# A change to a kernel

A Trainium2 kernel in raw Bass. Each change is traced through the code before it is run; then its result is given, and at the end why.

## The inputs

From the reference program:

~~~python
D_MODEL = 1024
BATCH = 1
SEQ = 256
DEPTH = 2
GRID_W = 64
CTX_LEN = 256
N_MIXERS = 2
N_ATTN_LAYERS = (DEPTH + N_MIXERS - 1) // N_MIXERS
N_RET_LAYERS = DEPTH // N_MIXERS
HEAD_DIM = 64
N_HEADS = D_MODEL // HEAD_DIM
N_KV_HEADS = N_HEADS // 4
GQA_GROUP = N_HEADS // N_KV_HEADS
WINDOW = 128
ATTN_BLOCK = 128
ATTN_PROJ = (N_HEADS + 2 * N_KV_HEADS) * HEAD_DIM
RET_HEADS = D_MODEL // 256
RET_QK_DIM = D_MODEL // RET_HEADS
RET_V_DIM = 2 * D_MODEL // RET_HEADS
RET_VWIDTH = 2 * D_MODEL
RET_CHUNK = 128
RET_PROJ = 2 * D_MODEL + 2 * RET_VWIDTH
D_FF = -(-8 * D_MODEL // (3 * 256)) * 256
ROPE_BASE = 10000.0
EPS = 1e-6
NEG_INF = -1e30
CHUNK = 64
WIN_CHUNKS = WINDOW // CHUNK
BAND = (WIN_CHUNKS + 1) * CHUNK
ATTN_WIDTH = D_MODEL // 2
N_Q_HEADS = ATTN_WIDTH // HEAD_DIM
N_KV_HEADS_2 = N_Q_HEADS // 4
KV_WIDTH = N_KV_HEADS_2 * HEAD_DIM
LRU_WIDTH = D_MODEL
LRU_BLOCKS = 16
LRU_BLOCK = LRU_WIDTH // LRU_BLOCKS
CONV_WIDTH = 4
LRU_C = 8.0
N_MEM = 256
def setup_inputs(seed=0):
    out = dict(first_inputs(seed))
    for name, value in second_inputs(seed + 1).items():
        if name != "x":
            out[name + "_2"] = value
    return out
def setup_inputs(seed=0):
    import zlib
    import numpy as np
    out = dict(_drawn_inputs(seed))
    spreads = {}
    factors = {'norm1_g': 6.348,
     'norm2_g': 5.336,
     'attn_q_norm': 8.0,
     'attn_k_norm': 8.0,
     'attn_sink': 8.0,
     'ret_gn_g': 8.0,
     'gate_bias_2': 3.754,
     'attn_sinks_2': 200.0,
     'lru_ba_2': 64.0,
     'lru_bx_2': 200.0,
     'mem_norm_2': 8.0,
     'ffn1_norm_2': 8.0,
     'w_attn_out_2': 12.498,
     'conv_w_2': 7.709,
     'conv_b_2': 64.0,
     'lru_wa_2': 8.0,
     'lru_wx_2': 24.435,
     'lru_lambda_2': 8.0,
     'ffn2_norm_2': 8.0,
     'w_lru_out_2': 2.852}
    for name, (base, spread) in spreads.items():
        noise = np.random.default_rng([zlib.crc32(name.encode()), seed]).standard_normal(out[name].shape)
        drawn = base * np.exp(spread * noise) if base else spread * noise
        out[name] = jnp.asarray(drawn.astype(out[name].dtype))
    for name, factor in factors.items():
        out[name] = (out[name] * factor).astype(out[name].dtype)
    return out
~~~

## The kernel

This version passes the check below. Parts that the changes do not touch are left out, as marked.

~~~python
from contextlib import ExitStack
import numpy as np
import concourse.bass as bass
from concourse import mybir
F32 = mybir.dt.float32
F32R = mybir.dt.float32r
ALU = mybir.AluOpType
ACT = mybir.ActivationFunctionType
P = 128
D = 1024
DC = D // P
S = 256
FF = 2816
FC = FF // P
COLS = 256
KCH = 4
SLOTS = 4
# ... lines 18 to 20 left out
HEADS, HD, GROUP = 16, 64, 4
RH, RQ, RV = 4, 256, 512
WH = 8
MH = 4
# ... lines 25 to 27 left out
def shape_constants():
    tok = np.arange(S)
# ... lines 30 to 60 left out
    at, width = {}, 0
    for name, a in parts.items():
        at[name] = (width, a.shape[1])
        width += a.shape[1]
    return np.concatenate([np.asarray(a, np.float32) for a in parts.values()], axis=1), at
class Job:
    def __init__(self, unit_chunks, ends, iters, acts_from=0):
        self.unit_chunks = unit_chunks
        self.ends = ends
        self.iters = iters
        self.body = len(unit_chunks)
        self.per = len(ends)
        self.unit0 = self.block0 = self.unit_step = self.block_step = self.load0 = 0
        assert self.body % SLOTS == 0 and self.per % 2 == 0
    def unit(self, l, it, p):
        return self.unit0 + p + it * self.body + (l * self.unit_step if self.unit_step else 0)
    def split(self, l, it, p):
        return self.unit(l, it, p) - self.unit0 + self.split0
    def block(self, l, it, b):
        return self.block0 + b + it * self.per + (l * self.block_step if self.block_step else 0)
    def taken(self, l, it, b):
        return self.block(l, it, b) + 3
    def done(self, l=None):
        return self.taken(l, self.iters - 1, self.per - 1)
    def loaded(self, l, it, p):
        return 16 * (self.load0 // SLOTS + p // SLOTS + 1) + it * (16 * self.body // SLOTS) \
            + (l * (16 * self.unit_step // SLOTS) if self.unit_step else 0)
def columns(k_chunks, n):
    per_block = [KCH] * (k_chunks // KCH) + ([k_chunks % KCH] if k_chunks % KCH else [])
    blocks = 2
    while len(per_block) * blocks % SLOTS:
# ... lines 92 to 105 stand in the diff
        "attn_out": columns(4, D), "lru_out": two(D), "mem_out": columns(4, D), "w_out": two(D),
        "gub": two(2 * FF), "dnb": columns(FC, D),
    }
    u = b = 0
    for name in FIRST + SECOND:
        if name == SECOND[0]:
            u2, b2 = u, b
        jobs[name].unit0, jobs[name].block0 = u, b
        u += jobs[name].iters * jobs[name].body
        if name not in ADA:
            b += jobs[name].iters * jobs[name].per
# ... lines 117 to 128 stand in the diff
    JOBS[name].split0 = JOBS[name].unit0 - unsplit_before(name)
    JOBS[name].load0 = JOBS[name].unit0 - ringed_before(name)
def job_before(name):
    order = FIRST + SECOND
    return order[order.index(name) - 1] if name != order[0] else None
LOWS1, LOWS2 = ("rg", "gu1"), ("gua", "gub")
# ... lines 135 to 151 left out
SIDE = ("ada0b", "ada1")
def side_unit(k):
    first = JOBS[SIDE[0]]
# ... lines 155 to 170 stand in the diff
        turns[2 * t] = g
    assert max(turns) < 4 * HEADS
    return turns
SIDE_TURNS = side_turns()
ITEMS0, ITEMS_WIN, ITEMS_MEM = 4 * HEADS, 2 * WH, 2 * MH
PAIRS0, PAIRS_WIN, PAIRS_MEM = HEADS // 2, WH // 2, MH
# ... lines 177 to 191 left out
    first = [5 if n in BOTH else 4 for n in SQUARED1]
# ... lines 193 to 195 left out
def build(nc, a, out, const_at):
    J = JOBS
    st = ExitStack()
    with st:
        def sb(name, shape, dt=F32, on=st):
            return on.enter_context(nc.sbuf_tensor(name, shape, dt))
        def sem(name):
            return st.enter_context(nc.semaphore(name))
        with ExitStack() as on:
            ring = sb("ring", [P, 3 * SLOTS, KCH, COLS], F32, on)
        raw = sb("raw", [P, SLOTS, KCH, COLS])
# ... lines 207 to 214 left out
        mod = sb("mod", [P, 2, 48, 2])
# ... lines 216 to 220 left out
        sel = sb("sel", [P, 32])
        slopes = sb("slopes", [P, WH])
        c_act = sb("c_act", [P, 16])
        std = sb("std", [P, S])
# ... lines 225 to 241 left out
        gstd = sb("gstd", [P, 2])
        def arena(*parts):
            with ExitStack() as on:
# ... lines 245 to 250 stand in the diff
            ("c_pad", [P, DC, 62], F32), ("extra", [P, EXTRA, KCH, COLS], F32))
        (qk, v_tok, k_dup, _, sq_b, sd_b, rot_b, headsum, headback, partner, cos_a, sin_a) = arena(
            ("qk", [P, 10, 2 * S], F32), ("v_tok", [P, 4, 256], F32), ("k_dup", [P, 4, 2 * S], F32),
# ... lines 254 to 274 left out
        ahead, behind, since = tabs[:, 0], tabs[:, 1], tabs[:, 2]
# ... lines 276 to 285 left out
        acc = st.enter_context(nc.psum_tensor("acc", [P, 2, 2, 512], F32))
        wk = st.enter_context(nc.psum_tensor("wk", [P, 4, 512], F32))
        sc_ps = [wk[:, 0], wk[:, 1]]
        pt_ps = [wk[:, 2], acc[:, 0, 1]]
        o_ps = [wk[:, 3], acc[:, 1, 1]]
        ro_ps = [[wk[:, 2], wk[:, 3]], [acc[:, 1, 0], acc[:, 1, 1]]]
        lru_ps = [acc[:, 0], acc[:, 1], wk[:, 0:2], wk[:, 2:4]]
# ... lines 293 to 299 stand in the diff
        acc_free = sem("acc_free")
        x_done = sem("x_done")
        in_x, in_c, in_m = sem("in_x"), sem("in_c"), sem("in_m")
# ... lines 303 to 309 left out
        ada_taken, ada_sum, mod_ok, gain_ok = sem("ada_taken"), sem("ada_sum"), sem("mod_ok"), sem("gain_ok")
# ... lines 311 to 317 left out
        s_ok, m_raw, m_ok, p_ok, den_ok, rec_ok, pn_ok, t_ok, pt_ok = [sem(k) for k in (
            "s_ok", "m_raw", "m_ok", "p_ok", "den_ok", "rec_ok", "pn_ok", "t_ok", "pt_ok")]
        o_ok, o_hi_ok, o_done = sem("o_ok"), sem("o_hi_ok"), sem("o_done")
# ... lines 321 to 336 left out
        fin_t, stored = sem("fin_t"), sem("stored")
        fin_y, fin_sum, fin_std, fin_rec = sem("fin_y"), sem("fin_sum"), sem("fin_std"), sem("fin_rec")
        fin_ok = [sem("fin_ok_0"), sem("fin_ok_1")]
# ... lines 340 to 351 stand in the diff
        def chunks(w, k0, nk):
            return w[k0 * P:(k0 + nk) * P, :].rearrange("(k p) n -> p k n", p=P)
        def heads_first():
# ... lines 355 to 413 left out
        fin_ps = [[wk[:, 0], wk[:, 1]], [wk[:, 2], wk[:, 3]]]
        fin_rows = xT[:, :, S:2 * S]
        block = st.enter_context(nc.Block())
        @block.sync
        def _(sp):
            def stream(name, src, l=None):
# ... lines 420 to 426 stand in the diff
                            sp.wait_ge(units_used, job.unit(l, it, p) + 1)
                        elif held and name in ADA:
                            sp.wait_ge(lo_done, J[held].split(l, J[held].iters - 1, J[held].body - SLOTS + p) + SLOTS + 1)
                        elif held:
                            sp.wait_ge(lo_done, job.split(l, it, p) + 1)
                        s = src(l, it, p)
                        slot = raw[:, p % SLOTS]
                        dst = slot[:, 0:s.shape[1], :] if s.shape[2] == COLS else \
                            slot[:, 0:2, :].rearrange("p k n -> p (k n)").rearrange("p (c j) -> p c j", j=64)
                        sp.dma_start(dst, s).then_inc(load[p % SLOTS], 16)
                before = job_before(name)
                if job.iters == 1:
                    one(0)
                elif before is None or (before in ADA) != (name in ADA):
                    one(0, before)
                    with sp.Fori(1, job.iters) as it:
                        one(it)
                else:
                    with sp.Fori(0, job.iters) as it:
                        one(it)
            def plain(w, k_chunks, col0=0, n=None):
                per = -(-k_chunks // KCH)
                n = n or w.shape[-1]
                def src(l, it, p):
                    m = w if l is None else w[l]
                    b, u = divmod(p, per)
                    blocks = 2
                    while per * blocks % SLOTS:
                        blocks += 2
                    k0 = u * KCH
                    view = chunks(m, k0, min(KCH, k_chunks - k0))[:, :, col0:col0 + n]
                    wide = view[:, :, bass.ts(it, blocks * COLS)]
                    return wide[:, :, b * COLS:(b + 1) * COLS]
                return src
            def wide(w, col0, n):
                def src(l, it, p):
                    m = w if l is None else w[l]
                    u, b = divmod(p, 2)
                    return chunks(m, u * KCH, KCH)[:, :, col0:col0 + n][:, :, bass.ts(it, 2 * COLS)][:, :, b * COLS:(b + 1) * COLS]
# ... lines 466 to 480 stand in the diff
                    m = (gate, up)[b] if l is None else (gate, up)[b][l]
                    return chunks(m, u * KCH, KCH)[:, :, bass.ts(it, COLS)]
                return src
            sp.dma_start(ident[:, :], const("ident")).then_inc(in_prm0, 16)
            sp.dma_start(prm_rows[0:96, 0, :], a["ada_b"].rearrange("l (r f) -> (l r) f", f=P)).then_inc(in_prm0, 16)
            sp.dma_start(prm_rows[96:104, 0, :], a["c"].rearrange("l (r f) -> (l r) f", f=P)).then_inc(in_prm0, 16)
            sp.dma_start(prm_rows[104:112, 0, :], a["c_ctx"].rearrange("(r f) -> r f", f=P)).then_inc(in_prm0, 16)
            sp.dma_start(prm_rows[112:128, 0, :], a["norm1_g"].rearrange("l (r f) -> (l r) f", f=P)).then_inc(in_prm0, 16)
            first_units = plain(a["ada_w"][0], DC, 0, 2 * D)
            for k in range(4 * SLOTS):
                sp.dma_start(first_unit(k), first_units(None, k // SLOTS, k % SLOTS)).then_inc(ada_load[k], 16)
            wqkv = a["attn_w_qkv"][0]
# ... lines 493 to 503 stand in the diff
            stream("rq", plain(wr, DC, 0, D))
            stream("rk", plain(wr, DC, D, D))
            stream("rv", wide(wr, 2 * D, 2 * D))
            stream("rg", plain(wr, DC, 4 * D, 2 * D))
            stream("rwo", plain(a["ret_w_o"][0], 16))
# ... lines 509 to 535 left out
            for r in range(2):
                sp.wait_ge(fin_ok[r], 2)
                sp.dma_start(out[0, r * P:(r + 1) * P, :], rows[:, r * D:(r + 1) * D]).then_inc(stored, 16)
            sp.wait_ge(stored, 32)
        @block.gpsimd
        def _(pool):
            def tokens(dst, src, s):
                for r in range(2):
                    pool.dma_start(dst[:, r * D:(r + 1) * D], src[0, r * P:(r + 1) * P, :]).then_inc(s, 16)
# ... lines 545 to 547 left out
            pool.dma_start(sel[:, :], const("sel")).then_inc(in_ones, 16)
            for l in range(LAYERS2):
                at = 0
                for name, n in (("gate_bias_2", 24), ("conv_w_2", 32), ("ffn1_norm_2", 8), ("mix_norm_2", 8), ("conv_b_2", 8),
                                ("lru_ba_2", 8), ("lru_bx_2", 8), ("lru_lambda_2", 8), ("mem_norm_2", 8), ("ffn2_norm_2", 8)):
                    src = a[name][l].rearrange("w (r f) -> (w r) f", f=P) if name == "conv_w_2" else \
                        a[name][l].rearrange("(r f) -> r f", f=P)
                    pool.dma_start(prm_rows[at:at + n, 1 + l, :], src).then_inc(in_prm, 16)
# ... lines 556 to 588 left out
            pool.wait_ge(acc_free, J["dn0"].done())
# ... lines 590 to 605 left out
            for l in range(LAYERS2):
# ... lines 607 to 609 left out
                first, _, _ = attn_base("second", l)
                for h in range(WH):
# ... lines 612 to 616 left out
                    if h >= 4:
                        pool.wait_ge(m_raw, first + 4 * ((h - 4) // 2) + 4)
# ... lines 619 to 628 left out
        def _(pe):
            def unit_ready(job, l, it, p):
                pe.wait_ge(lo_done, job.split(l, it, p) + SLOTS + 1)
# ... lines 632 to 638 stand in the diff
                    for p in range(start, job.body):
                        b, u = divmod(p, per)
                        if u == 0 and free and isinstance(it, int) and it == 0:
                            pe.wait_ge(acc_free, free[b])
                        elif u == 0:
                            slot_free(job, l, it, b)
                        if needs:
                            pe.wait_ge(*needs(u, b))
# ... lines 647 to 660 left out
                        else:
                            t = tok if not callable(tok) else tok(b)
                            for cb in range(2):
                                o = acc[:, b % 2, cb, 0:t.stop - t.start] if merged is None else acc[:, b % 2, cb, :]
                                for k in range(nk):
# ... lines 666 to 668 left out
                                    if scaled is not None and isinstance(it, int) and cb == 0 and b == 0 and kk % 2 == 0:
                                        pe.wait_ge(y_ok_c, scaled + kk // 2 + 1)
# ... lines 671 to 681 left out
                        mm.then_inc(units_used, 1)
# ... lines 683 to 686 left out
                if isinstance(normed, tuple):
                    slot_free(job, l, 0, 0)
                    for half in range(2):
                        t = slice(half * S, half * S + S)
                        for p in range(per):
                            if not half:
                                unit_ready(job, l, 0, p)
                            for cb in range(2):
                                for k in range(KCH):
                                    if cb == 0:
                                        pe.wait_ge(h_ok, normed[half] + p * KCH + k + 1)
# ... lines 698 to 702 left out
                            if half:
                                mm.then_inc(units_used, 1)
                    one(0, per)
                    with pe.Fori(1, job.iters) as it:
                        one(it)
# ... lines 708 to 713 stand in the diff
                    with pe.Fori(1, job.iters) as it:
                        one(it)
                elif job.iters == 1:
                    one(0)
                elif free:
# ... lines 719 to 724 left out
            def wide_product(name, l, it, tiles, banks, free):
                job = J[name]
                for u in range(2):
                    unit_ready(job, l, it, 2 * u + 1)
                    for n, r in enumerate(tiles):
                        if u == 0 and free[n]:
                            pe.wait_ge(acc_free, free[n])
# ... lines 732 to 736 left out
                    mm.then_inc(units_used, 2)
            def rv_product():
                job = J["rv"]
                for it in range(job.iters):
                    if it == 0:
                        free = [job.block(None, 0, 0) + 1, None, job.block(None, 0, 1) + 1, None]
                    elif it == 1:
                        free = [None] * 4
                    else:
                        free = [job.taken(None, it - 2, 0), None, job.taken(None, it - 2, 1), None]
                    wide_product("rv", None, it, range(4), rv_ps[it % 2], free)
            def modulation(landed, u, row, bank, first):
# ... lines 749 to 751 left out
                mm.then_inc(units_used, 1)
            def first_modulation(n):
                pe.wait_ge(ada_load[n], 16)
                modulation(first_unit(n), n % 2, n // 2 * 2, side_bank(1), n == 0)
            def side_modulation(k):
                g = group_of(k)
# ... lines 758 to 771 stand in the diff
                pe.wait_ge(both_ok, pooled_both(name, 2))
                for half in range(2):
                    t = slice(half * S, half * S + S)
                    pe.wait_ge(sqb_ok, squared_before(name, None) + 4 + half)
                    for n, src in enumerate((sq_total[:, t], act_buf[:, 0, t], act_buf[:, 1, t])):
# ... lines 777 to 784 left out
            def norm(n, half, l=None):
                pe.wait_ge(sq_ok, n + 1 if l is None else 3 + l)
                src, dst = normed_in(n, half), norm_sums(n, half)
# ... lines 788 to 790 left out
            def turn_in(src, s, banks):
                pe.wait_ge(s, 32)
                for g in range(4):
# ... lines 794 to 797 left out
                    dst = banks[g].rearrange("p (c t) -> p c t", c=2)
# ... lines 799 to 803 left out
            def attention(which, blocks, l=None, beside=None, turns={}):
                first, pair0, _ = attn_base(which, l)
                again = which != "first"
                steps = 2 * len(blocks)
                for s in attn_steps(blocks):
                    if s < steps:
                        gs, _ = blocks[s // 2]
                        if s or again:
                            pe.wait_ge(m_raw, first + 2 * s)
# ... lines 813 to 818 left out
                    if 0 <= t < steps:
                        gs, _ = blocks[t // 2]
                        for n, G in enumerate(gs):
# ... lines 822 to 825 left out
                            for c in range(G["nk"] // P):
                                mm = pe.transpose(pt_ps[n][:, c * P:(c + 1) * P], G["probs"][:, j % PROBS, c * P:(c + 1) * P], ident[:, :])
                            if j in turns:
# ... lines 829 to 835 stand in the diff
                        gs, _ = blocks[q]
                        pe.wait_ge(pt_ok, first + 4 * q + 4)
                        for G in gs:
                            if G["pair"] >= 2 or again:
                                pe.wait_ge(o_done, pair0 + G["pair"] - 1)
                        tiles = gs[0]["nk"] // P
                        for c in range(tiles):
                            for n, G in enumerate(gs):
# ... lines 844 to 851 stand in the diff
            def turn_parameters(dst, tiles):
                for t in tiles:
                    n = (P, CUR, CUR, PRM3)[t]
                    mm = pe.transpose(dst[:, t * P:t * P + n], prm_rows[0:n, t, :], ident[0:n, 0:n])
# ... lines 856 to 868 left out
            norm(0, 0)
            modulation_units(2)
            pe.wait_ge(x_done, X_START)
# ... lines 872 to 878 stand in the diff
            pe.wait_ge(mod_ok, 1)
            turn_parameters(wk[:, 0], range(1, 4))
            pe.wait_ge(prm_ok, 3)
            def head_sums(cs):
                pe.wait_ge(in_attn, 96)
                for c in cs:
                    pe.wait_ge(hsq, c + 1)
                    pe.matmul(wk[0:20, 0, :], headsum[:, c, :], sq_b[:, c % 2, :], start=(c == 0), stop=(c == 9)).then_inc(hss, 1)
# ... lines 887 to 890 left out
            for c in range(11):
                if c < 10:
                    if c >= 2:
                        pe.wait_ge(hn, c - 1)
                    pe.matmul(wk[:, 1 + c % 2, :], headback[:, HEAD_ORDER[c], :], sd_b[:, 0, :], start=True, stop=True).then_inc(hback, 1)
# ... lines 896 to 900 left out
                    pe.matmul(part_ps[b % 2][:, 0:S], partner[:, :], qk[:, HEAD_ORDER[b], 0:S], start=True, stop=True).then_inc(hperm, 1)
                beside_first(c - 11)
            pe.wait_ge(hqk, 10)
# ... lines 904 to 911 stand in the diff
            rv_product()
            product("rg", merged=h_all, free=[J["rv"].taken(None, 2, 0), J["rv"].taken(None, 2, 1)])
            def scores(h):
                pe.wait_ge(rope_ok, 8)
                pe.wait_ge(acc_free, J["rv"].done())
# ... lines 917 to 924 left out
            def values(h):
                pe.wait_ge(acc_free, J["rv"].done())
                pe.wait_ge(rp_ok, 2 * h + 2)
                if h == 1:
                    pe.wait_ge(acc_free, J["rg"].done())
# ... lines 930 to 936 left out
            def turn_y(h):
                if h:
                    pe.wait_ge(z_ok, h)
                else:
                    pe.wait_ge(acc_free, J["rg"].done())
# ... lines 942 to 959 left out
            for l in range(LAYERS2):
# ... lines 961 to 1003 left out
                def recurrence_out(i):
# ... lines 1005 to 1019 left out
                    if quarter == 3:
                        mm.then_inc(units_used, 1)
                recurrence_out(-1)
                attention("second", heads_second(), l, recurrence_out)
                _, pair0, _ = attn_base("second", l)
# ... lines 1025 to 1048 left out
            token_sums([sq_of[:, 1, 0, :], sq_of[:, 1, 1, :]], False, True).then_inc(fin_sum, 1)
            turn_rows(range(6, 8))
        @block.scalar
        def _(act):
# ... lines 1053 to 1059 stand in the diff
                act.wait_ge(zero_ok, 1 + l)
                src = raw[:, p, 0:2, :].rearrange("p k n -> p (k n)").rearrange("p (c j) -> p c j", j=64)
                dst = w_diag[:, p - 2, 0].rearrange("p (c j) -> p c j", j=P)
                act.copy(dst[0:64, :, 0:64], src[0:64])
                act.copy(dst[64:128, :, 64:128], src[64:128]).then_inc(hi_done, 1)
            def block_done(job, l, it, b):
                act.wait_ge(units_used, job.unit(l, it, job.ends[b]) + SLOTS + 1)
# ... lines 1067 to 1088 left out
            def rest(name, evac, l=None, table=None, between=(), first=LAG):
                job, late = J[name], evac[1] if isinstance(evac, tuple) else None
# ... lines 1091 to 1130 left out
            def deviations(n, half, shift=None, split_out=True, layer=0, between=None, then=None):
                t = slice(half * S, half * S + S)
                src = normed_in(n, half)
# ... lines 1134 to 1160 left out
            def pair_high(n, shift, layer=0, between=None, beside=None):
                for half in range(2):
                    if half and between:
                        between()
                    for c in range(DC):
                        act.wait_ge(nf_ok, (n + half) * 8 + c + 1)
                        act.activation(h_hi[:, c, half * S:half * S + S], normed_in(n + half, half)[:, c, :], ACT.Identity,
                                       bias=mod[:, layer, shift * 8 + c, half:half + 1]).then_inc(nh_ok, 1)
# ... lines 1169 to 1187 left out
            def attention(which, blocks, l=None, beside=None, turns={}):
# ... lines 1189 to 1191 left out
                for s in attn_steps(blocks):
# ... lines 1193 to 1195 left out
                    if s < steps:
                        gs, _ = blocks[s // 2]
# ... lines 1198 to 1208 left out
                    if 0 <= t < steps:
                        gs, _ = blocks[t // 2]
                        q, r = divmod(t, 2)
                        for n, G in enumerate(gs):
                            j = 2 * t + n
                            tiles = G["nk"] // P
                            act.wait_ge(t_ok, first + j + 1)
                            if q >= 2 or again:
# ... lines 1217 to 1223 stand in the diff
                    q = block_at(s, H_LAG, blocks)
                    if q is not None:
                        for _, o, hi, _ in blocks[q][1]:
# ... lines 1227 to 1233 stand in the diff
            def scaled_high(name, n, gain_col):
                def evac(l, it, b):
                    k = it * J[name].per + b
                    act.wait_ge(acc_free, J[name].taken(l, it, b))
                    if gain_col is not None:
# ... lines 1239 to 1246 left out
            def q0(l, it, b):
                act.copy(qk[:, bass.ts(it, 4), :][:, 2 * b:2 * b + 2, :], acc[:, b % 2]).then_inc(acc_free, 1)
            def kv0(l, it, b):
                if b == 0:
                    act.copy(qk[:, 8:10, :], acc[:, 0]).then_inc(acc_free, 1)
# ... lines 1252 to 1254 left out
            def gate_up(name, T, n0):
                def evac(l, it, b):
# ... lines 1257 to 1261 left out
                    else:
                        act.wait_ge(acc_free, J[name].taken(l, it, 1))
                        act.copy(hid_hi[:, bass.ts(it, 2), :], act_buf[:]).then_inc(hid_hi_ok, 1)
                return evac
            def gate_up_merged(name, n0, scaled):
                buf, up = act_buf[:, :, 0:S], act_buf[:, :, S:2 * S]
                def evac(l, it, b):
                    n = n0 + it + (l * 22 if l is not None else 0)
                    if b == 0:
                        act.wait_ge(hid_ok, n)
                        act.copy(buf, acc[:, 0, :, S:2 * S]).then_inc(low_ok, 1)
                    else:
                        act.copy(up, acc[:, 1, :, S:2 * S]).then_inc(low_ok, 1)
# ... lines 1275 to 1279 left out
                def late(l, it):
                    n = n0 + it + (l * 22 if l is not None else 0)
                    act.wait_ge(gm_ok, n - 10)
                    act.copy(hid_hi[:, bass.ts(it, 2), 0:S], buf).then_inc(hid_hi_ok, 1)
# ... lines 1284 to 1295 left out
            def rv(l, it, b):
                act.wait_ge(rope_ok, 8)
                src = (acc[:, 0], acc[:, 1], wk[:, 0:2], wk[:, 2:4])[2 * (it % 2) + b]
                act.copy(r_v[:, 2 * b:2 * b + 2, it * 2 * COLS:(it + 1) * 2 * COLS], src).then_inc(acc_free, 1)
            def rg(l, it, b):
                dst = lambda: r_g[:, bass.ts(it, 4), :][:, 2 * b:2 * b + 2, :]
                act.copy(dst(), acc[:, b % 2, :, S:2 * S]).then_inc(low_ok, 1)
                act.wait_ge(acc_free, J["rg"].taken(l, it, b))
                dst = dst()
# ... lines 1305 to 1319 left out
            def kvlru(l, it, b):
                if b == 0:
                    act.copy(v_T[:], acc[:, 0, 0, 0:S]).then_inc(acc_free, 1)
# ... lines 1323 to 1327 left out
                else:
                    dst, bias = (R, BA) if b < 4 else (GI, BX)
# ... lines 1330 to 1334 left out
            def q_e(l, it, b):
                act.copy(q_2[:, 2 * b:2 * b + 2, :], acc[:, b, :, 0:S]).then_inc(acc_free, 1)
            def cq_e(l, it, b):
                act.copy(cq_2[:, 2 * b:2 * b + 2, :], acc[:, b, :, 0:S]).then_inc(acc_free, 1)
            def mem_out(l, it, b):
                act.wait_ge(mg_ok, 1 + b + l * 4)
                act.copy(h_hi[:, 2 * b:2 * b + 2, S:2 * S], gates[:, 2 * b:2 * b + 2, :]).then_inc(mgh_ok, 1)
# ... lines 1342 to 1345 left out
            act.copy(c_pad[:, :, 30:32], c_act[:].rearrange("p (w k) -> p k w", w=2)).then_inc(c_wide_ok, 1)
# ... lines 1347 to 1355 left out
            for c in range(10):
                if c == 8:
                    tail("kv0", kv0)
                act.wait_ge(acc_free, J["kv0"].taken(None, 0, 0) if c >= 8 else J["q0"].done())
# ... lines 1360 to 1364 left out
            act.activation(sd_b[0:20, 0, :], wk[0:20, 0, :], ACT.Sqrt, bias=eps[0:20, 0:1], scale=1.0 / HD).then_inc(hstd, 1)
            act.preload_act_table(ACT.Exp)
            for i in range(-SIDE_START - 1, 0):
                beside_first(i)
                c = {-7: 0, -5: 1}.get(i)
                if c is not None:
                    act.wait_ge(hqk, c + 1)
                    for g in range(2):
                        for half in range(2):
                            act.copy(k_dup[64 * half:64 * half + 64, 2 * c + g, :], qk[64 * g:64 * g + 64, 8 + c, :]).then_inc(kd_ok, 1)
# ... lines 1375 to 1388 stand in the diff
            pair_deviations(4, 0, 1, lambda: step("rq", None, None, 0, 3))
            rest("rq", rope(0, False), first=4)
            head("rk", None, "rq", rope(0, False))
            rest("rk", rope(4, True))
            head("rv", None, "rk", rope(4, True))
# ... lines 1394 to 1405 left out
            def z_high(h):
                act.wait_ge(z_ok, h + 1)
                act.copy(z_hi[:, 4 * h:4 * h + 4, :], act_buf[:].rearrange("p a (b t) -> p (a b) t", b=2)).then_inc(zh_ok, 1)
# ... lines 1409 to 1515 left out
        def _(dve):
            def split(job, l, it, p):
                s, nk = p % SLOTS, job.unit_chunks[p]
                dve.wait_ge(hi_done, job.split(l, it, p) + 1)
                dve.tensor_tensor(w_lo[:, s, 0:nk, :], raw[:, s, 0:nk, :], w_hi[:, s, 0:nk, :], ALU.subtract).then_inc(lo_done, 1)
            def split_diag(job, l, p):
                src = raw[:, p, 0:2, :].rearrange("p k n -> p (k n)").rearrange("p (c j) -> p c j", j=64)
# ... lines 1523 to 1550 left out
            def rest(name, evac, l=None, between=(), first=LAG):
                job, late = J[name], evac[1] if isinstance(evac, tuple) else None
# ... lines 1553 to 1617 left out
            def attention(which, blocks, l=None, beside=None):
                first, pair0, _ = attn_base(which, l)
                again = which != "first"
                steps = 2 * len(blocks)
                for s in attn_steps(blocks):
                    if s < steps:
                        gs, _ = blocks[s // 2]
# ... lines 1625 to 1645 left out
                    if 0 <= t < steps:
                        gs, _ = blocks[t // 2]
# ... lines 1648 to 1725 left out
            def residual2_last(name, factor, bpi):
                plain = residual2_merged(name, factor, bpi, None, None)
# ... lines 1728 to 1735 left out
            def gate_up_merged(name, n0, scaled):
# ... lines 1737 to 1751 left out
                def late(l, it):
# ... lines 1753 to 1798 left out
            def modulations(n, layer, src, c0, c1):
                dve.tensor_tensor(mod[:, layer, c0:c1, :], src, prm[:, 0, 48 * layer + c0:48 * layer + c1].unsqueeze(2)
                                  .broadcast_to((P, c1 - c0, 2)), ALU.add).then_inc(mod_ok, 1)
                dve.wait_ge(mod_ok, n)
                for k, norm_g in ((0, prm[:, 0, NORM1 + 8 * layer:NORM1 + 8 * layer + 8]), (1, prm[:, 3, NORM2 + 8 * layer:NORM2 + 8 * layer + 8])):
                    if c0 <= 8 + 24 * k < c1:
                        dve.scalar_tensor_tensor(gain[:, layer, k], mod[:, layer, 8 + 24 * k:16 + 24 * k, :], 1.0,
                                                 norm_g.unsqueeze(2).broadcast_to((P, DC, 2)), ALU.add, ALU.mult).then_inc(gain_ok, 1)
                dve.wait_ge(gain_ok, (1, 2, 4)[n - 1])
# ... lines 1808 to 1835 left out
            dve.tensor_copy(prm[:, 3, 0:PRM3], wk[:, 0, 3 * P:3 * P + PRM3]).then_inc(prm_ok, 1)
# ... lines 1837 to 1885 left out
            lam = soft[:, 8:24].rearrange("p (l n) -> p l n", l=2)
            dve.tensor_scalar(lam_s[:, :, 0, :], lam, -8.0, None, ALU.mult)
            chained(dve.tensor_scalar(lam_s[:, :, 1, :], lam, -16.0, None, ALU.mult))
# ... lines 1889 to 1900 stand in the diff
            dve.wait_ge(in_rope, 32)
            rest("rq", rope(0, r_q), first=4)
            head("rk", None, "rq", rope(0, r_q))
            rest("rk", rope(4, r_k))
            head("rv", None, "rk", rope(4, r_k))
# ... lines 1906 to 1925 left out
            rg = add_high("rg", four(r_g))
# ... lines 1927 to 1982 left out
            for l in range(LAYERS2):
# ... lines 1984 to 2008 left out
                def conv(g, w):
                    if w == 0:
                        dve.wait_ge(acc_free, J["xr"].taken(l, g, 1))
                    for i in range(4):
                        c, before = 4 * g + i, 16 * g + 4 * (w - 1) + i + 1 + l * 32
                        src, tap = XR[:, c, 1 + w:1 + w + S], cur[:, CONV_W + 8 * w + c:CONV_W + 8 * w + c + 1]
# ... lines 2015 to 2119 left out
        data = table if name == "shape_constants" else np.ascontiguousarray(inputs[name])
# ... lines 2121 to 2126 left out
~~~

## The check

Each version is built for the chip and then run in the instruction-level simulator with its race detector on. The run must end, and the outputs must be finite and agree with the reference within bounds. A version can fail by a data race, a semaphore race, a deadlock, NaN or inf, wrong values, a read of memory that it has not written, or a refusal by the build. The simulator fills memory that was never written with NaN and refuses most reads of bytes that still belong to an earlier tile.

## Change 1, to the kernel above

~~~diff
--- before.py
+++ after.py
@@ -92,14 +92,14 @@
         blocks += 2
     units = per_block * blocks
     return Job(units, [len(per_block) * (b + 1) - 1 for b in range(blocks)], n // COLS // blocks)
-FIRST = ["ada0a", "q0", "kv0", "ada0b", "ada1", "wo0", "gu0", "dn0", "rq", "rk", "rv", "rg", "rwo", "gu1", "dn1"]
+FIRST = ["ada0a", "q0", "kv0", "ada0b", "ada1", "wo0", "ada1b", "gu0", "dn0", "rq", "rk", "rv", "rg", "rwo", "gu1", "dn1"]
 SECOND = ["gua", "dna", "memk", "memv", "xr", "yr", "q", "kvlru", "gates", "cq", "lru_out", "attn_out",
           "mem_out", "w_out", "gub", "dnb"]
 def plan():
     two = lambda n: columns(DC, n)
     jobs = {
         "ada0a": two(2 * D), "ada0b": two(4 * D), "q0": two(D), "kv0": two(512), "wo0": two(D), "gu0": two(2 * FF), "dn0": columns(FC, D),
-        "ada1": two(6 * D), "rq": two(D), "rk": two(D), "rv": Job([KCH] * 4, [3, 3], 4), "rg": two(2 * D), "rwo": columns(16, D),
+        "ada1": two(4 * D), "ada1b": two(2 * D), "rq": two(D), "rk": two(D), "rv": Job([KCH] * 4, [3, 3], 4), "rg": two(2 * D), "rwo": columns(16, D),
         "gu1": two(2 * FF), "dn1": columns(FC, D),
         "gua": two(2 * FF), "dna": columns(FC, D), "memk": two(512), "memv": Job([KCH] * 4, [3, 3], 1), "xr": two(D), "yr": two(D),
         "gates": two(3 * D), "kvlru": Job([4, 4, 2, 2], [1, 1, 2, 2, 3, 3], 1), "q": two(512), "cq": two(512),
@@ -117,12 +117,13 @@
     for name in SECOND:
         jobs[name].unit_step, jobs[name].block_step = u - u2, b - b2
     return jobs
-ADA = ("ada0a", "ada0b", "ada1")
+ADA = ("ada0a", "ada0b", "ada1", "ada1b")
 JOBS = plan()
 def unsplit_before(name):
     return sum(J.iters * J.body for n, J in JOBS.items() if n in ADA and J.unit0 < JOBS[name].unit0)
 EXTRA = 5
-RING = EXTRA + 3 * SLOTS
+RING = 3 * SLOTS
+TAIL, LATE = 60, 64
 def ringed_before(name):
     return sum(J.iters * J.body for n, J in JOBS.items() if n in ADA and J.unit0 < JOBS[name].unit0)
 for name in JOBS:
@@ -155,16 +156,27 @@
     name = SIDE[0] if k < first.body * first.iters else SIDE[1]
     k -= 0 if name == SIDE[0] else first.body * first.iters
     return name, k // JOBS[name].body, k % JOBS[name].body
-SIDE_UNITS = sum(JOBS[n].body * JOBS[n].iters for n in SIDE)
+SIDE_UNITS = sum(JOBS[n].body * JOBS[n].iters for n in SIDE + ("ada1b",))
 SIDE_START = 10
 def side_step(k):
-    return k * 9 // 10 - SIDE_START
-SIDE_GROUPS = [(0, 32), (32, 64), (64, 80)]
+    return k * 12 // 10 - SIDE_START
+def side_place(k):
+    if k < EXTRA or TAIL <= k < LATE:
+        return "extra", k % TAIL
+    if k >= LATE:
+        return ("late", k - LATE) if k < LATE + 15 else ("extra", EXTRA - 1)
+    return "ring", (k - EXTRA) % RING
+def side_landing(k):
+    where = lambda j: side_place(j)[1] + (EXTRA if side_place(j)[0] == "ring" else 0)
+    n = where(k)
+    return n, 16 * ((n < 4 * SLOTS) + sum(where(j) == n for j in range(k + 1)))
+SIDE_GROUPS = [(0, 32), (32, 56), (56, 80)]
 def group_of(k):
     return [g for g, (k0, k1) in enumerate(SIDE_GROUPS) if k0 <= k < k1][0]
 def side_turns():
     turns = {}
-    for g, (_, k1) in enumerate(SIDE_GROUPS):
+    for g, (_, k1) in enumerate(SIDE_GROUPS[:2]):
+        k1 = min(k1, TAIL)
         t = -(-side_step(k1 - 1) // 2)
         while t % 4 < 2:
             t += 1
@@ -245,6 +257,7 @@
                 return [sb(n, s, d, on) for n, s, d in parts]
         hid_all = arena(("hid_all", [P, 2, FC, 2 * S], F32R))[0]
         hid_hi, hid_lo = hid_all[:, 0], hid_all[:, 1]
+        late = arena(("late", [P, 15, KCH, COLS], F32))[0]
         nf, nf_c, rows_c, prm_rows, ada_in, _, ada_s, c_pad, extra = arena(
             ("nf", [P, DC, S], F32), ("nf_c", [P, DC, S], F32), ("rows_c", [P, 2 * D], F32), ("prm_rows", [P, 4, P], F32),
             ("ada_in", [P, 2 * SLOTS, KCH, COLS], F32), ("ada_skip", [P, 592], F32), ("ada_s", [P, 4, COLS], F32),
@@ -293,7 +306,7 @@
         rv_ps = [[acc[:, n // 2, n % 2] for n in range(4)], [wk[:, n] for n in range(4)]]
         ry_ps = [[acc[:, 0, 0], acc[:, 0, 1]]] * (RH - 1) + [[wk[:, 0], wk[:, 1]]]
         load = [sem(f"load{k}") for k in range(SLOTS)]
-        ada_load = [sem(f"ada_load{k}") for k in range(RING)]
+        ada_load = [sem(f"ada_load{k}") for k in range(4 * SLOTS + 1)]
         hi_done = sem("hi_done")
         lo_done = sem("lo_done")
         units_used = sem("units_used")
@@ -340,12 +353,10 @@
         def first_unit(k):
             return ring[:, SLOTS + k] if k < 2 * SLOTS else ada_in[:, k - 2 * SLOTS]
         def side_slot(k):
-            n = k % RING
-            return extra[:, n] if n < EXTRA else ring[:, n - EXTRA]
-        def side_landed(k):
-            return 16 * (k // RING + 1 + (k % RING < 4 * SLOTS))
+            tile, n = side_place(k)
+            return {"extra": extra, "ring": ring, "late": late}[tile][:, n]
         def side_bank(g):
-            return acc[:, g % 2, 0, 0:COLS]
+            return wk[:, 1, 0:COLS] if g == 2 else acc[:, g, 0, 0:COLS]
         def const(name):
             o, n = const_at[name]
             return a["shape_constants"][:, o:o + n]
@@ -420,7 +431,7 @@
                 job = J[name]
                 def one(it, after=name):
                     for p in range(job.body):
-                        held = after if p < SLOTS else name
+                        held = after if p < SLOTS and name != "gu0" else name
                         if held in ADA and name == "q0":
                             held = None
                         if held in ADA:
@@ -466,15 +477,34 @@
                 return src
             def side_stream(src):
                 kv, first = J["kv0"], J[SIDE[0]].unit0
-                for k in range(EXTRA, SIDE_UNITS):
+                for k in range(EXTRA, LATE):
                     name, it, p = side_unit(k)
-                    if k < EXTRA + SLOTS:
-                        sp.wait_ge(lo_done, kv.split(None, kv.iters - 1, k - EXTRA) + SLOTS + 1)
-                    elif k < RING:
-                        sp.wait_ge(units_used, kv.unit(None, kv.iters - 1, (k - EXTRA) % SLOTS) + SLOTS + 1)
+                    tile, n = side_place(k)
+                    if tile == "extra":
+                        sp.wait_ge(units_used, first + n + SLOTS + 1)
+                    elif k < EXTRA + SLOTS:
+                        sp.wait_ge(lo_done, kv.split(None, kv.iters - 1, n) + SLOTS + 1)
+                    elif k < EXTRA + RING:
+                        sp.wait_ge(units_used, kv.unit(None, kv.iters - 1, n % SLOTS) + SLOTS + 1)
                     else:
                         sp.wait_ge(units_used, first + k - RING + SLOTS + 1)
-                    sp.dma_start(side_slot(k), src[name](None, it, p)).then_inc(ada_load[k % RING], 16)
+                    load_side(src, k)
+            def load_side(src, k):
+                name, it, p = side_unit(k)
+                sp.dma_start(side_slot(k), src[name](None, it, p)).then_inc(ada_load[side_landing(k)[0]], 16)
+            def beside_wo0(src, side):
+                job = J["wo0"]
+                for n in range(job.body * job.iters):
+                    if n < SLOTS:
+                        sp.wait_ge(units_used, J[SIDE[0]].unit0 + TAIL + SLOTS)
+                    else:
+                        sp.wait_ge(lo_done, job.split(None, 0, n) + 1)
+                    sp.dma_start(raw[:, n % SLOTS], src(None, n // job.body, n % job.body)).then_inc(load[n % SLOTS], 16)
+                    if n >= SLOTS:
+                        if n == SLOTS:
+                            sp.wait_ge(o_done, PAIRS0)
+                        for k in range(LATE + 4 * (n - SLOTS), min(LATE + 4 * (n - SLOTS) + 4, SIDE_UNITS)):
+                            load_side(side, k)
             def gate_up(gate, up):
                 def src(l, it, p):
                     b, u = divmod(p, 2)
@@ -493,11 +523,10 @@
             stream("q0", plain(wqkv, DC, 0, D))
             side = {"ada0b": plain(a["ada_w"][0], DC, 2 * D, 4 * D), "ada1": plain(a["ada_w"][1], DC)}
             for k in range(EXTRA):
-                name, it, p = side_unit(k)
-                sp.dma_start(side_slot(k), side[name](None, it, p)).then_inc(ada_load[k], 16)
+                load_side(side, k)
             stream("kv0", plain(wqkv, DC, D, 512))
             side_stream(side)
-            stream("wo0", plain(a["attn_w_o"][0], DC))
+            beside_wo0(plain(a["attn_w_o"][0], DC), side)
             stream("gu0", gate_up(a["ffn_w_in"][0][:, 0:FF], a["ffn_w_in"][0][:, FF:2 * FF]))
             stream("dn0", plain(a["ffn_w_out"][0], FC))
             wr = a["ret_w_qkvg"][0]
@@ -632,7 +661,8 @@
             def slot_free(job, l, it, b):
                 pe.wait_ge(acc_free, job.block(l, it, b) + 1)
             def product(name, l=None, hi=h_hi, lo=h_lo, tok=slice(0, S), rows_of=None, needs=None, normed=None, squared=False,
-                        after=None, scaled=None, sums=None, merged=None, free=None):
+                        after=None, scaled=None, sums=None, merged=None, free=None,
+                        sums_after=None):
                 job = J[name]
                 per = job.body // job.per
                 def one(it, start=0):
@@ -708,6 +738,8 @@
                 elif squared:
                     for it in range(job.iters):
                         one(it)
+                    if sums_after:
+                        sums_after()
                     both_sums(name) if name in BOTH else pooled_sum(name)
                 elif sums:
                     one(0)
@@ -758,14 +790,15 @@
                 n = k - SIDE_GROUPS[g][0]
                 if n == 0:
                     pe.wait_ge(acc_free, J["kv0"].done())
-                    if g >= 1:
-                        pe.wait_ge(ada_taken, g)
-                pe.wait_ge(ada_load[k % RING], side_landed(k))
+                    if g == 2:
+                        pe.wait_ge(m_raw, ITEMS0)
+                sem_k, landed = side_landing(k)
+                pe.wait_ge(ada_load[sem_k], landed)
                 modulation(side_slot(k), n % 2, n // 2 * 2, side_bank(g), n == 0)
-            def turn_modulations(at, n, dst):
+            def turn_modulations(src, n, dst):
                 o = dst.rearrange("p (i h w) -> p h i w", h=2, w=2)
                 for h in range(2):
-                    mm = pe.matmul(o[:, h], ada_s[:, at, h * P:(h + 1) * P], sel[:, 0:2 * n].rearrange("p (i w) -> p i w", w=2),
+                    mm = pe.matmul(o[:, h], src[:, h * P:(h + 1) * P], sel[:, 0:2 * n].rearrange("p (i w) -> p i w", w=2),
                                    start=True, stop=True)
                 return mm
             def both_sums(name):
@@ -829,7 +862,7 @@
                                 g = turns[j]
                                 blocks_g = (SIDE_GROUPS[g][1] - SIDE_GROUPS[g][0]) // 2
                                 pe.wait_ge(ada_taken, g + 2)
-                                mm = turn_modulations(1 + g, blocks_g, pt_ps[n][:, S:S + 4 * blocks_g])
+                                mm = turn_modulations(ada_s[:, 1 + g], blocks_g, pt_ps[n][:, S:S + 4 * blocks_g])
                             mm.then_inc(t_ok, 1)
                     q = block_at(s, O_LAG, blocks)
                     if q is not None:
@@ -844,8 +877,11 @@
                                 mm = pe.matmul(G["out"], G["v"][c], G["probs_t"][:, 2 * (q % 2) + n, c, :], start=(c == 0),
                                                stop=(c == tiles - 1), skip_group_check=True)
                         mm.then_inc(o_ok, 1)
+            def late_modulations(k0, k1):
+                for k in range(k0, k1):
+                    side_modulation(k)
             def beside_first(i):
-                for k in range(SIDE_UNITS):
+                for k in range(56):
                     if side_step(k) + 2 == i:
                         side_modulation(k)
             pe.wait_ge(in_prm0, 16 * 5)
@@ -872,7 +908,7 @@
             norm(1, 1)
             modulation_units(3)
             pe.wait_ge(ada_taken, 1)
-            turn_modulations(0, 8, wk[:, 0, 0:32]).then_inc(ada_sum, 1)
+            turn_modulations(ada_s[:, 0], 8, wk[:, 0, 0:32]).then_inc(ada_sum, 1)
             both = slice(0, 2 * S)
             product("q0", tok=both, normed=(0, 8))
             pe.wait_ge(in_prm, 16 * PRM_DMAS)
@@ -904,8 +940,13 @@
             pe.wait_ge(kd_ok, 8)
             pe.wait_ge(acc_free, J["kv0"].done())
             attention("first", heads_first(), None, beside_first, SIDE_TURNS)
-            product("wo0", tok=both, needs=lambda u, b: (o_done, PAIRS0), squared=True)
+            for k in range(56, LATE):
+                side_modulation(k)
+            product("wo0", tok=both, needs=lambda u, b: (o_done, PAIRS0), squared=True, sums_after=lambda: late_modulations(LATE, 70))
+            late_modulations(70, SIDE_UNITS)
             product("gu0", tok=both, normed=(8 * 2, 8 * 3))
+            pe.wait_ge(ada_taken, 4)
+            turn_modulations(std, 12, wk[:, 0, 0:48]).then_inc(ada_sum, 1)
             product("dn0", hi=hid_hi, lo=hid_lo, tok=both, needs=lambda u, b: (hid_ok, min(2 * u + 2, 11)), squared=True)
             product("rq", normed=8 * 4)
             product("rk", tok=both, needs=lambda u, b: (h_ok, 8 * 6))
@@ -1053,7 +1094,8 @@
             def split(job, l, it, p):
                 s, nk = p % SLOTS, job.unit_chunks[p]
                 act.wait_ge(load[s], job.loaded(l, it, p))
-                act.wait_ge(units_used, job.unit(l, it, p) + 1)
+                behind = J["ada1b"].body * J["ada1b"].iters if job is J["gu0"] and isinstance(it, int) and it == 0 else 0
+                act.wait_ge(units_used, job.unit(l, it, p) + 1 - behind)
                 act.copy(w_hi[:, s, 0:nk, :], raw[:, s, 0:nk, :]).then_inc(hi_done, 1)
             def split_diag(job, l, p):
                 act.wait_ge(load[p], job.loaded(l, 0, p))
@@ -1217,7 +1259,7 @@
                                 act.wait_ge(o_ok, block0 + q - 1)
                             if j in turns:
                                 g = turns[j]
-                                c0, c1 = ((16, 48), (0, 32), (32, 48))[g]
+                                c0, c1 = ((16, 48), (0, 24))[g]
                                 act.copy(mod[:, min(g, 1), c0:c1, :], pt_ps[n][:, S:S + 2 * (c1 - c0)].rearrange("p (c w) -> p c w", w=2))
                             act.copy(G["probs_t"][:, 2 * (q % 2) + n, 0:tiles, r * P:(r + 1) * P],
                                      pt_ps[n][:, 0:tiles * P].rearrange("p (t q) -> p t q", q=P)).then_inc(pt_ok, 1)
@@ -1227,7 +1269,7 @@
                             act.wait_ge(o_ok, block0 + q + 1)
                             act.copy(hi, o).then_inc(o_hi_ok, 1)
             def beside_first(i):
-                for g, (_, k1) in enumerate(SIDE_GROUPS):
+                for g, (_, k1) in enumerate(SIDE_GROUPS[:2]):
                     if side_step(k1 - 1) + 3 == i:
                         act.wait_ge(units_used, J[SIDE[0]].unit0 + k1 + SLOTS)
                         act.copy(ada_s[:, 1 + g, :], side_bank(g)).then_inc(ada_taken, 1)
@@ -1375,14 +1417,18 @@
             attention("first", heads_first(), None, beside_first, SIDE_TURNS)
             act.wait_ge(soft_v, 1)
             act.activation(soft_e[:], soft_t[:], ACT.Exp).then_inc(soft_a, 1)
-            act.wait_ge(units_used, J["wo0"].unit0 + SLOTS)
+            act.wait_ge(units_used, J[SIDE[0]].unit0 + TAIL + SLOTS)
             head("wo0")
             rest("wo0", squared_both("wo0"), None, None, [lambda: None] * J["wo0"].iters)
             act.preload_act_table(ACT.Sqrt)
             head("gu0", None, "wo0", squared_both("wo0"))
             pair_deviations(2, 3)
+            act.wait_ge(units_used, J["gu0"].unit0 + SLOTS)
+            act.copy(std[:], side_bank(2)).then_inc(ada_taken, 1)
             rest("gu0", gate_up("gu0", 2 * S, 0), None, ACT.Silu)
             head("dn0", None, "gu0", gate_up("gu0", 2 * S, 0))
+            act.wait_ge(ada_sum, 2)
+            act.copy(mod[:, 1, 24:48, :], wk[:, 0, 0:48].rearrange("p (c w) -> p c w", w=2)).then_inc(ada_taken, 1)
             rest("dn0", squared_both("dn0"), None, None, [lambda: None] * J["dn0"].iters)
             act.preload_act_table(ACT.Sqrt)
             head("rq", None, "dn0", squared_both("dn0"))
@@ -1889,12 +1935,13 @@
             dve.wait_ge(pt_ok, ITEMS0)
             dve.wait_ge(units_used, J["ada1"].unit(None, J["ada1"].iters - 1, J["ada1"].body - 1) + SLOTS + 1)
             modulations(2, 0, mod[:, 0, 16:48, :], 16, 48)
-            modulations(3, 1, mod[:, 1], 0, 48)
             rest("wo0", residual("wo0", 0, 2))
             head("gu0", None, "wo0", residual("wo0", 0, 2))
             pair_norm(2, gain_at(0, 1), 3)
             rest("gu0", gate_up("gu0", 2 * S, 0))
             head("dn0", None, "gu0", gate_up("gu0", 2 * S, 0))
+            dve.wait_ge(ada_taken, 5)
+            modulations(3, 1, mod[:, 1], 0, 48)
             rest("dn0", residual("dn0", 0, 5))
             head("rq", None, "dn0", residual("dn0", 0, 5))
             pair_norm(4, gain_at(1, 0), 0, layer=1, between=lambda: step("rq", None, 0, 3))
~~~

### Trace

1. The hunks, in order.
 - Job lists: `ada1` becomes `two(4 * D)`, and `ada1b`, `two(2 * D)`, is placed after `wo0`.
 - `RING` goes from 17 to 12; `TAIL, LATE = 60, 64` is added.
 - `side_step`, `side_place`, `side_landing`, `SIDE_GROUPS` and `side_turns` are redefined or added.
 - A new arena tile `late`, 15 slots of 4 KiB per partition.
 - `ada_load` stays at 17 semaphores.
 - `side_bank(2)` moves to `wk[:, 1, 0:COLS]`.
 - SP gets `load_side` and `beside_wo0`, and the gu0 hold changes.
 - PE: modulations 56 to 79 come after attention, around wo0; `std` is turned after gu0.
 - ACT: `behind` in `split`, the copy into `std`, the copy into `mod`.
 - DVE: `modulations(3, ...)` is delayed until `ada_taken` 5.

2. Unit numbers. ada0a is 0..15, q0 16..23, kv0 24..27, ada0b 28..59, ada1 60..91, wo0 92..99, ada1b 100..115, and gu0 starts at 116. PE runs sides 0..63 (28 + 64 = 92), eight wo0 units (100), then sixteen late units (116). The counts agree. `side_unit(79)` gives ada1, it 11, p 3, which is inside the full 6*D source.

3. Does `behind` let ACT overwrite `w_hi` too early? The semaphore carries an offset of `SLOTS`. For gu0 p=0 the wait is 116 + 1 - 16 = 101, so 97 units are done, and wo0 unit 96, the previous user of slot 0, is among them. For p=3 it is 104, so 100 done. For it=1 p=0 it is 121, so gu0's first unit is done. This closes. SP's gu0 load at p=0 waits `lo_done` 21, with split0 = 116 - 96 = 20, so wo0 unit 4's split is done.

4. Turns. For g=0, `side_step(31)` = 27, t=14, turn 28, and ACT takes it at i=30. For g=1, `side_step(55)` = 56, t=28 moves to 30, turn 60, ACT at i=59. The maximum of 60 is under 64. The old last group had turn 62 with ACT at i=64, the same two-item distance as g=0 now. PE's last in-attention modulation is at i=58, while the old code reached 63.

5. Ring overlap with `raw`. Sides 5..59 use ring slots `(k-5)%12`. `beside_wo0` waits `units_used` 28 + 60 + 4 = 92 for n<4, so sides 0..59 are used. ACT waits the same value before `head("wo0")`. Sides 60..63 sit in `extra[0..3]`, loaded after units 0..3 are used. No overlap remains.

6. Is `late` written over live data? It occupies 60 KiB at the arena start. Its loads begin after `o_done` 8, when the last attention outputs exist. In the nf arena, nf, nf_c and rows_c take 24 KiB, which is late slots 0..5, units 64..69; PE reads those before `both_sums`, on which the gu0 norm depends. Slots 6..14 end at 60 KiB, below c_pad: 24 + 2 + 32 + 2.3 + 4 = 64.3 KiB. Hid writes by ACT come after the wait `gu0.unit0 + SLOTS`, when all 116 units are done. That place is ordered.

7. Bank `wk[:, 1]`. Unit 56 waits `m_raw` 64, so the scores have been read. Whether the wo0 sums use that bank depends on left-out lines. ACT's copy to `std` follows `pair_deviations`; PE reads it after `ada_taken` 4, and ACT waits `ada_sum` 2 before it goes on. `std` has its writer before its reader.

8. Semaphores of the side loads. `where(j)` adds `EXTRA` only for "ring". So extra n maps to `ada_load[n]`, ring n to `ada_load[5+n]`, and late n to `ada_load[n]` with no offset. Late slots 0..14 therefore share semaphores with both extra and ring. Is each pair on one semaphore ordered?

9. Semaphore 4. Its increments are first_unit(4) to 16, side 4 to 32, side 68 (late 4) to 48 and side 79 (`("extra", EXTRA - 1)`) to 64. For 68, `side_landing` gives 16*(1 + 2) = 48. SP issues 68 at n=5, after `lo_done` 12 + 5 + 1 = 18, and issues 79 at n=7, after `lo_done` 20. That value is DVE's split of wo0 p=3, which follows ACT's wait `units_used` 96, so 92 units are done, up to side 63. Nothing there has waited for 68. PE's wait for 68 at 48 comes in `late_modulations(LATE, 70)`, after all wo0 units.

10. Could something else make 68 land before 79 is issued? Between them SP waits only `lo_done` 19 and 20. The wo0 splits wait `load[...]`, which belongs to the raw DMAs, and the Trainium skill (DMA: Bandwidth & Descriptors) says completion is not FIFO per issuing engine. It also warns that two DMAs in flight on one semaphore can fill each other's count. This one stays open.

11. Semaphores 1 to 3. Side 61 waits for 48 on semaphore 1, and side 65 is issued at n=4, after `lo_done` 17 and `o_done` 8. `lo_done` 17 follows `units_used` 93, so 89 units are done, only up to side 60. PE may not yet have passed its wait for 61 when 65 is issued. Nor need it have passed its waits for 62 and 63 when 66 and 67 are issued. Semaphore 0 is safe, since side 60 is used by then.

12. Contrast with the old stream: side k+17 was issued after a `units_used` value that implied side k had been consumed, so every repeat was ordered. The new late part has only the `lo_done` holds, which protect `raw`.

13. Weighing. Slots, unit counts, turns and the arena hold up. The fault met is in the completion counts: sides 61..63 against 65..67, possibly, and above all 68 against 79 on `ada_load[4]`, with no ordering on any schedule. The first report should be a semaphore race, with a stale read as its consequence.

Verdict before the run: it fails with a semaphore race (chance of passing: 14 in 100).

### Result

The version passed the check. It also gave the right result on a Trainium2 chip.

## Why change 1 passed

A near version read memory that it had not written, or went out of bounds:

~~~text
RuntimeError: Attempt to read data for sbuf tensor ada_s (id: 56) accessed memory that's potentially conflicting with
  - hid_all (line 213, 
~~~

From that version to this one:

~~~diff
--- before.py
+++ after.py
@@ -796,8 +796,8 @@
                 pe.wait_ge(ada_load[sem_k], landed)
                 modulation(side_slot(k), n % 2, n // 2 * 2, side_bank(g), n == 0)
-            def turn_modulations(at, n, dst):
+            def turn_modulations(src, n, dst):
                 o = dst.rearrange("p (i h w) -> p h i w", h=2, w=2)
                 for h in range(2):
-                    mm = pe.matmul(o[:, h], ada_s[:, at, h * P:(h + 1) * P], sel[:, 0:2 * n].rearrange("p (i w) -> p i w", w=2),
+                    mm = pe.matmul(o[:, h], src[:, h * P:(h + 1) * P], sel[:, 0:2 * n].rearrange("p (i w) -> p i w", w=2),
                                    start=True, stop=True)
                 return mm
@@ -863,5 +863,5 @@
                                 blocks_g = (SIDE_GROUPS[g][1] - SIDE_GROUPS[g][0]) // 2
                                 pe.wait_ge(ada_taken, g + 2)
-                                mm = turn_modulations(1 + g, blocks_g, pt_ps[n][:, S:S + 4 * blocks_g])
+                                mm = turn_modulations(ada_s[:, 1 + g], blocks_g, pt_ps[n][:, S:S + 4 * blocks_g])
                             mm.then_inc(t_ok, 1)
                     q = block_at(s, O_LAG, blocks)
@@ -909,5 +909,5 @@
             modulation_units(3)
             pe.wait_ge(ada_taken, 1)
-            turn_modulations(0, 8, wk[:, 0, 0:32]).then_inc(ada_sum, 1)
+            turn_modulations(ada_s[:, 0], 8, wk[:, 0, 0:32]).then_inc(ada_sum, 1)
             both = slice(0, 2 * S)
             product("q0", tok=both, normed=(0, 8))
@@ -947,5 +947,5 @@
             product("gu0", tok=both, normed=(8 * 2, 8 * 3))
             pe.wait_ge(ada_taken, 4)
-            turn_modulations(3, 12, wk[:, 0, 0:48]).then_inc(ada_sum, 1)
+            turn_modulations(std, 12, wk[:, 0, 0:48]).then_inc(ada_sum, 1)
             product("dn0", hi=hid_hi, lo=hid_lo, tok=both, needs=lambda u, b: (hid_ok, min(2 * u + 2, 11)), squared=True)
             product("rq", normed=8 * 4)
@@ -1425,5 +1425,5 @@
             pair_deviations(2, 3)
             act.wait_ge(units_used, J["gu0"].unit0 + SLOTS)
-            act.copy(ada_s[:, 3, :], side_bank(2)).then_inc(ada_taken, 1)
+            act.copy(std[:], side_bank(2)).then_inc(ada_taken, 1)
             rest("gu0", gate_up("gu0", 2 * S, 0), None, ACT.Silu)
             head("dn0", None, "gu0", gate_up("gu0", 2 * S, 0))
~~~

The easiest place to break is where the last modulation sums wait between wo0 and the end of gu0. PE turns them only after `product("gu0", ...)`, by which time gu0 has written into `hid_all`.

By the printed arena shapes, `ada_s` starts at 24 + 2 + 32 KiB + 2368 bytes = 61760. Row 3 is bytes 64832 to 65856. `hid_all` is 90112 bytes from the same start, and its low half begins at 45056, so row 3 lies in low chunks 9 and 10.

The near version copied to `ada_s[:, 3, :]` and turned it there, and the simulator refused the read of `ada_s` as conflicting with `hid_all`. Here `act.copy(std[:], side_bank(2))` and `turn_modulations(std, 12, ...)` use `std`, which `sb("std", [P, S])` allocates outside the arenas. The rule, that the bytes must still belong to the tile read, comes from the check and the message.

`ada_taken` 4 orders copy before turn, and `act.wait_ge(ada_sum, 2)` keeps ACT from going on to its later work before the turn is done.

`late` ends at 61440, 320 bytes below `ada_s`. Its units are consumed before hid is written, since gu0's product follows `late_modulations(70, SIDE_UNITS)` on PE.

The trace in hindsight. The forecast was wrong. Step 13 took the shared `ada_load` counts for a fault that the check must report. The counts themselves are right: on `ada_load[4]`, side 68 brings 48 and side 79 brings 64, with no printed wait making 68 land before 79 is issued. The run reported no race there.

The Trainium skill (DMA: Bandwidth & Descriptors) still warns that a later DMA's engines can fill an earlier count. One right chip run does not remove that hazard in general. How the detector orders two loads issued by SP is likely what decided it, so the certainty in step 13 was unearned.

Step 12 said that the late part has only the `lo_done` holds, but `beside_wo0` also waits `o_done` before its first late load, as step 11 had noted; that wait does not order the pairs in question. Step 6 compared `late` with `c_pad`, though its nearer neighbour is `ada_s`. Step 7 checked only that `std` is written before it is read. It never asked why `std` replaced a row of `ada_s`; the `hid_all` shape and the late turn show the reason.

To carry over. When a change delays the read of a scratch row past a phase that reuses its arena, work out the row's byte range against every overlapping tile written before that read. Do not take repeated DMA counts on one semaphore for a sure report by the check: look first at what the reader and the issuer have already waited for.
